# A change to a kernel

A Trainium2 kernel in Tile. Each change is traced through the code before it is run; then its result is given, and at the end why.

## The inputs

From the reference program:

~~~python
D_MODEL = 1024
BATCH = 1
SEQ = 512
DEPTH = 2
CHUNK = 64
Q_BLOCK = 128
ROPE_THETA = 10000.0
NORM_EPS = 1e-6
F32 = jnp.float32
SSM_HEAD_DIM = 64
SSM_HEADS = D_MODEL // SSM_HEAD_DIM
SSM_INNER = SSM_HEADS * SSM_HEAD_DIM
SSM_STATE = 128
SSM_GROUPS = 2
CONV_WIDTH = 4
SSM_CONV_CH = SSM_INNER + 2 * SSM_GROUPS * SSM_STATE
DIFF_HEAD_DIM = 64
DIFF_HEADS = D_MODEL // (2 * DIFF_HEAD_DIM)
DIFF_WIDTH = DIFF_HEADS * 2 * DIFF_HEAD_DIM
EVEN_SIZES = (SSM_INNER, SSM_CONV_CH, SSM_HEADS, DIFF_WIDTH, DIFF_WIDTH, DIFF_WIDTH)
EVEN_IN = SSM_INNER + SSM_CONV_CH + SSM_HEADS + 3 * DIFF_WIDTH
EVEN_MIX = SSM_INNER + DIFF_WIDTH
S5_WIDTH = D_MODEL // 2
S5_GROUP = 16
S5_GROUPS = S5_WIDTH // S5_GROUP
S5_STATE = 64
MLA_HEADS = 8
MLA_NOPE = 64
MLA_ROPE = 32
MLA_V = 64
MLA_Q_RANK = 384
MLA_KV_RANK = 256
MLA_WIDTH = MLA_HEADS * MLA_V
ODD_SIZES = (S5_WIDTH, MLA_Q_RANK, MLA_KV_RANK, MLA_ROPE)
ODD_IN = S5_WIDTH + MLA_Q_RANK + MLA_KV_RANK + MLA_ROPE
~~~

The reference program's inputs, by name, type and shape:

~~~text
x: float32 [1, 512, 1024]
positions: int32 [1, 512]
norm_mix: float32 [2, 1024]
ev_w_in: float32 [1, 1024, 5648]
ev_conv_w: float32 [1, 4, 1536]
ev_conv_b: float32 [1, 1536]
ev_dt_bias: float32 [1, 16]
ev_a_log: float32 [1, 16]
ev_d_skip: float32 [1, 16]
ev_gate_norm: float32 [1, 1024]
ev_lambdas: float32 [1, 4, 64]
ev_subln: float32 [1, 128]
ev_w_out: float32 [1, 2048, 1024]
od_w_in: float32 [1, 1024, 1184]
od_lam_re: float32 [1, 32, 64]
od_lam_im: float32 [1, 32, 64]
od_log_step: float32 [1, 32]
od_b_re: float32 [1, 32, 64, 16]
od_b_im: float32 [1, 32, 64, 16]
od_c_re: float32 [1, 32, 16, 64]
od_c_im: float32 [1, 32, 16, 64]
od_d_skip: float32 [1, 512]
od_w_glu: float32 [1, 512, 512]
od_b_glu: float32 [1, 512]
od_q_norm: float32 [1, 384]
od_w_uq: float32 [1, 384, 768]
od_kv_norm: float32 [1, 256]
od_w_ukv: float32 [1, 256, 1024]
od_w_out: float32 [1, 1024, 1024]
norm_ffn: float32 [2, 1024]
ffn_gate: float32 [2, 1024, 2816]
ffn_up: float32 [2, 1024, 2816]
ffn_down: float32 [2, 2816, 1024]
norm_final: float32 [1024]
~~~

## The kernel

This version passes the check below. Parts that the changes do not touch are left out, as marked.

~~~python
import math
from contextlib import ExitStack
import numpy as np
import concourse.bass as bass
import concourse.tile as tile
from concourse import mybir
from concourse._compat import with_exitstack
F32 = mybir.dt.float32
F32R = mybir.dt.float32r
BF16 = mybir.dt.bfloat16
I32 = mybir.dt.int32
AF = mybir.ActivationFunctionType
# ... lines 13 to 15 left out
P = 128
T = 512
# ... lines 18 to 98 left out
def _bc(ap, shape, axis):
    return ap.unsqueeze(axis).broadcast_to(shape)
class Trunk:
# ... lines 102 to 107 left out
    def pool(self, ctx, name, bufs=1, space=None):
# ... lines 109 to 119 left out
    def ps(self, tag):
        return self.t(self.pp[tag], [P, T], tag)
# ... lines 122 to 204 left out
        held, self.held = self.held, None
        for evac, ps in held:
            evac(ps)
    def drive(self, items):
        us = [x for x in items if isinstance(x, dict)]
        nxt = {id(u): v for u, v in zip(us, us[1:])}
        seen = set()
        for u in us:
            if u["keep"] is None or u["keep"] not in seen:
                self.left[u["key"]] = self.left.get(u["key"], 0) + 1
            seen.add(u["keep"])
        self.order = list(self.left)
        self.prep(us[0])
        for x in items:
            if isinstance(x, dict):
                if id(x) in nxt:
                    self.prep(nxt[id(x)])
                self.fetch()
                self.compute(x)
            else:
                x()
        self.flush()
# ... lines 227 to 272 left out
    def rstd_tm(self, acc, n, tag="rs", pre=None, scale=1.0):
# ... lines 274 to 288 left out
    def rstd_row(self, rtm, dst=None):
        nc = self.nc
        ps = self.sm_tile()
        for b in range(4):
            nc.tensor.matmul(ps[:, b * P:(b + 1) * P], lhsT=rtm[:, b:b + 1].broadcast_to([P, P]), rhs=self.ident,
# ... lines 294 to 326 left out
    def setup(self):
# ... lines 328 to 330 left out
        pad = self.pool(ctx, "pad")
        self.hp = self.pool(ctx, "hp")
        self.xnp = self.pool(ctx, "xnp")
        self.tmp = self.pool(ctx, "tmp")
        self.wraw = self.pool(ctx, "wraw", 2)
        self.whl = self.pool(ctx, "whl", 2)
        nc.gpsimd.memset(self.t(pad, [P, PAD], "pad")[:, 0:1], 0.0)
        self.pp = {n: self.pool(ctx, "ps_" + n, b, PSUM) for n, b in (("mm", 2), ("sc", 2), ("tp", 2), ("po", 2))}
        self.n_unit = 0
        self.raws, self.kept, self.left = {}, {}, {}
        self.queue, self.held = [], None
        self.cst_sb = self.t(cp, [P, NCST], "cst")
        self.par_sb = self.t(cp, [P, NPAR], "par")
        nc.scalar.dma_start(out=self.par_sb, in_=self.a["par"])
        nc.scalar.dma_start(out=self.cst_sb, in_=self.a["cst"])
        self.ident = self.cst("ident")
        self.ones = self.t(cp, [P, P], "ones")
        nc.gpsimd.memset(self.ones, 1.0)
        self.mrow = self.t(cp, [1, P], "mrow", BF16)
        nc.gpsimd.memset(self.mrow[:, 0:64], 1.0)
        nc.gpsimd.memset(self.mrow[:, 64:128], 0.0)
        self.nrow = self.t(cp, [1, 64], "nrow", BF16)
        nc.gpsimd.memset(self.nrow, NEG)
        self.rowb = self.t(cp, [P, 32], "rowb")
        nc.scalar.dma_start(out=self.rowb, in_=self.a["rowp"].broadcast_to([P, 32]))
        self.sel = self.t(cp, [64, 16], "sel", F32R)
        nc.scalar.copy(out=self.sel, in_=self.cst("sel")[0:64, :])
        self.halfpi = self.t(cp, [P, 1], "hpi")
        nc.gpsimd.memset(self.halfpi, math.pi / 2)
        self.h = [self.t(self.hp, [P, T], f"h{i}") for i in range(KD)]
        self.xn = [None] * KD
        nc.sync.dma_start(out=self.h[0], in_=self.a["xt"][0:P, :])
    def load_x(self):
        nc = self.nc
        for i in range(KD):
            if i:
                nc.sync.dma_start(out=self.h[i], in_=self.a["xt"][i * P:(i + 1) * P, :])
            if i == 3:
                self.raws["bc0"] = self.wload("bc0")
        for i in range(KD):
            self.xn[i] = self.split_x(self.xnp, f"x{i}", self.h[i], self.par("nm0", i))
    def first_squares(self, sq):
        nc = self.nc
        for i in range(KD):
            nc.scalar.activation(out=sq[i], in_=self.h[i], func=AF.Square)
            if i % 2:
                nc.vector.tensor_tensor(out=sq[i], in0=sq[i], in1=sq[i - 1], op=ALU.add)
                if i > 1:
                    nc.vector.tensor_tensor(out=sq[i], in0=sq[i], in1=sq[i - 2], op=ALU.add)
        return {"acc": sq[KD - 1]}
    @staticmethod
    def run(gen):
        for _ in gen:
            pass
    def turns(self, f, ang, tmp, w=T, pool=False):
        v = self.nc.vector
        e = self.nc.gpsimd if pool else v
        hi, lo, g, r = tmp
        v.tensor_copy(out=hi, in_=ang)
        hf = hi.bitcast(F32)
        e.tensor_tensor(out=lo, in0=ang, in1=hf, op=ALU.subtract)
        for n, (src, c) in enumerate(((hf, INV2PI[0]), (lo, INV2PI[0]), (hf, INV2PI[1]))):
            yield
            v.tensor_scalar(out=g, in0=src, scalar1=c, scalar2=None, op0=ALU.mult)
            v.tensor_scalar(out=r, in0=g, scalar1=MAGIC, scalar2=MAGIC, op0=ALU.add, op1=ALU.subtract)
            if n == 0:
                e.tensor_tensor(out=f, in0=g, in1=r, op=ALU.subtract)
            else:
                e.tensor_tensor(out=g, in0=g, in1=r, op=ALU.subtract)
                e.tensor_tensor(out=f, in0=f, in1=g, op=ALU.add)
        yield
        v.scalar_tensor_tensor(out=f, in0=lo, scalar=INV2PI[1], in1=f, op0=ALU.mult, op1=ALU.add)
        v.scalar_tensor_tensor(out=f, in0=ang, scalar=INV2PI[2], in1=f, op0=ALU.mult, op1=ALU.add)
        self.wrap(f, r, pool)
    def wrap(self, f, r, pool=False):
        v = self.nc.vector
        e = self.nc.gpsimd if pool else v
        v.tensor_scalar(out=r, in0=f, scalar1=MAGIC, scalar2=MAGIC, op0=ALU.add, op1=ALU.subtract)
        e.tensor_tensor(out=f, in0=f, in1=r, op=ALU.subtract)
        v.tensor_scalar(out=f, in0=f, scalar1=-0.4999999, scalar2=0.4999999, op0=ALU.max, op1=ALU.min)
# ... lines 411 to 419 stand in the diff
        self.sincos(cos, cos, sin, sg, tmp[1])
    def sincos(self, f, cos, sin, sg, tmp):
        nc = self.nc
        nc.scalar.activation(out=sin, in_=f, func=AF.Sin, scale=sg)
        nc.scalar.activation(out=tmp, in_=f, func=AF.Abs)
        nc.scalar.activation(out=cos, in_=tmp, func=AF.Sin, bias=self.halfpi, scale=-2.0 * math.pi)
    def even(self, E):
        nc, a = self.nc, self.a
        V, A, G, PE = nc.vector, nc.scalar, nc.gpsimd, nc.tensor
        ident = self.ident
        xs8 = lambda: self.xn
        ctx = ExitStack()
        sp = ssp = None
        def t2(tag, dt=F32, bufs=None):
            return self.t(sp, [P, T], tag, dt, bufs)
        def sm(tag, w=64, dt=F32, bufs=None):
            return self.t(ssp, [P, w], "s_" + tag, dt, bufs)
        def start():
            nonlocal sp, ssp
            sp, ssp = self.pool(ctx, "ev"), self.pool(ctx, "evs")
            self.load_x()
            self.held = []
        def first_norm():
            E["st"] = self.first_squares([t2(x) for x in ("hs00", "hs01", "hs02", "hs10", "hs11", "hs12", "fx0",
                                                          "fx1")])
            E["mask"] = sm("mask", P)
            nc.sync.dma_start(out=E["mask"], in_=a["mask"])
            self.norm_done(E)
            self.rope = {n: self.t(self.cp, [P, T], "rope_" + n) for n in ("cos", "sin")}
            tq = [t2("qa0", F32R if i == 2 else F32, 2) for i in range(2)]
            tq += [t2("qa1", F32R if i == 0 else F32, 2) for i in range(2)] + [t2("eb1")]
            E["rope"] = self.rope_tables(self.rope["cos"], self.rope["sin"], self.cst("if64"), self.cst("sg64"), tq, True)
        def rope_step():
            next(E["rope"], None)
        def ropes():
            for n in ("cos", "sin"):
                V.tensor_tensor(out=self.rope[n], in0=self.rope[n], in1=E["rbc"], op=ALU.mult)
        def raw_tile():
            return self.t(ssp, [P, T + 4], "qraw", bufs=2)
        def lam():
            lp = sm("lp", 2)
            V.memset(lp, 0.0)
            lam4 = self.par("lam", 0, 4)
            V.tensor_tensor(out=lp[0:64, :], in0=lam4[0:64, 0:4:2], in1=lam4[0:64, 1:4:2], op=ALU.mult)
            psl = self.sm_tile()
            PE.matmul(psl[:, 0:2], lhsT=self.ones, rhs=lp, start=True, stop=True)
            le = sm("le", 2)
            A.activation(out=le, in_=psl[:, 0:2], func=AF.Exp)
            E["nlam"] = sm("nlam", 1)
            V.scalar_tensor_tensor(out=E["nlam"], in0=le[:, 1:2], scalar=-LAM_INIT, in1=le[:, 0:1], op0=ALU.add,
                                   op1=ALU.subtract)
        def ev_dt(_, ps):
            E["dt16"] = t2("eb0")[0:16, :]
            A.copy(out=E["dt16"], in_=ps[:16, :])
            self.later(1, steps1)
            self.later(5, steps2)
            self.later(6, steps3)
        def steps1():
            psd = self.sm_tile()
            for b in range(4):
                PE.transpose(psd[:, b * 16:(b + 1) * 16], E["dt16"][:, b * P:(b + 1) * P], ident[0:16, 0:16])
            xv = sm("xv")
            for b in range(4):
                V.scalar_tensor_tensor(out=xv[:, b * 16:(b + 1) * 16], in0=psd[:, b * 16:(b + 1) * 16],
                                       scalar=E["rtm"][:, b:b + 1], in1=self.rowb[:, 0:16], op0=ALU.mult,
                                       op1=ALU.add)
            e, w, z, z2, pl = (sm(n) for n in ("e", "w", "z", "z2", "pl"))
            V.scalar_tensor_tensor(out=w, in0=xv, scalar=-1.0, in1=xv, op0=ALU.mult, op1=ALU.min)
            A.activation(out=e, in_=w, func=AF.Exp)
            V.tensor_scalar(out=w, in0=e, scalar1=2.0, scalar2=None, op0=ALU.add)
            V.reciprocal(out=w, in_=w)
            V.tensor_tensor(out=z, in0=e, in1=w, op=ALU.mult)
            V.tensor_tensor(out=z2, in0=z, in1=z, op=ALU.mult)
            V.tensor_scalar(out=pl, in0=z2, scalar1=2.0 / 17, scalar2=2.0 / 15, op0=ALU.mult, op1=ALU.add)
            for c in (13, 11, 9, 7, 5, 3, 1):
                V.tensor_tensor(out=pl, in0=pl, in1=z2, op=ALU.mult)
                V.tensor_scalar(out=pl, in0=pl, scalar1=2.0 / c, scalar2=None, op0=ALU.add)
            V.tensor_tensor(out=pl, in0=pl, in1=z, op=ALU.mult)
            dtm = E["dtm"] = sm("dtm")
            V.scalar_tensor_tensor(out=dtm, in0=xv, scalar=0.0, in1=pl, op0=ALU.max, op1=ALU.add)
# ... lines 500 to 583 left out
        def head_decay(h, eb):
            ps = self.ps("sc")
            PE.matmul(ps, lhsT=self.sel[:, h:h + 1].broadcast_to([64, P]), rhs=E["acsr"], start=True, stop=True)
# ... lines 587 to 601 left out
        def pair_out(i, eb, ms):
# ... lines 603 to 607 left out
            for c in range(4):
                for hh in range(2):
                    co = ((2 * i + hh) % 8) * 64
                    PE.matmul(py[hh * 64:hh * 64 + 64, c * P:(c + 1) * P], lhsT=xdt[g][c][:, co:co + 64],
                              rhs=ms[hh][:, c * P:(c + 1) * P], start=True, stop=True)
# ... lines 613 to 640 left out
        W = {}
# ... lines 642 to 711 left out
        def scores(hd, qb):
            (qa, q2), (k1, k2) = qs[hd], ks[hd]
            if qb == 3:
                W["ss", hd] = sm("ss", 8, bufs=2)
            ss = W["ss", hd]
            n = (qb + 1) * P
            qsl = slice(qb * P, (qb + 1) * P)
            nm = sm("nmx", 2, bufs=2)
            pp = W["pp", hd, qb] = [t2(((("md1", "xs7"), ("hs12", "pp1")) if hd > 2 else (("md1", "fx0"), ("fx1", "pp1")))[c][qb % 2])
                                    for c in range(2)]
            for c in range(2):
# ... lines 723 to 726 left out
                A.activation(out=pp[c][:, :n], in_=ps[:, :n], func=AF.Exp, bias=nm[:, c:c + 1],
                             accum_out=ss[:, 2 * qb + c:2 * qb + c + 1])
            rr = sm("rr", 1, bufs=2)
            V.reciprocal(out=rr, in_=ss[:, 2 * qb + 1:2 * qb + 2])
            V.scalar_tensor_tensor(out=rr, in0=ss[:, 2 * qb:2 * qb + 1], scalar=E["nlam"], in1=rr, op0=ALU.mult,
                                   op1=ALU.mult)
            V.scalar_tensor_tensor(out=pp[0][:, :n], in0=pp[1][:, :n], scalar=rr, in1=pp[0][:, :n], op0=ALU.mult,
                                   op1=ALU.add)
        def flip(hd, qb):
            n = (qb + 1) * P
            pp = W["pp", hd, qb]
            tp = self.sm_tile()
            for kb in range(qb + 1):
                PE.transpose(tp[:, kb * P:(kb + 1) * P], pp[0][:, kb * P:(kb + 1) * P], ident)
            pt = W["pt", hd, qb] = t2(("eb1", "hs11")[qb % 2])
            A.copy(out=pt[:, :n], in_=tp[:, :n])
        def attend(hd, qb):
            if qb == 3:
                W["po", hd] = self.ps("po")
                W["sq", hd] = sm("sq", 4, bufs=2)
            po, s2, pt = W["po", hd], W["sq", hd], W["pt", hd, qb]
            qsl = slice(qb * P, (qb + 1) * P)
            for kb in range(qb + 1):
                o = (kb % 2) * 256 + (hd % 2) * P
                PE.matmul(po[:, qsl], lhsT=pt[:, kb * P:(kb + 1) * P], rhs=vt[hd - hd % 2 + kb // 2][:, o:o + P],
                          start=kb == 0, stop=kb == qb)
            junk = sm("junk", P)
            A.activation(out=junk[:, 0:P], in_=po[:, qsl], func=AF.Square, accum_out=s2[:, qb:qb + 1])
            if qb > 0:
                return
            ss = W["ss", hd]
# ... lines 758 to 766 left out
            o = W["o", hd] = t2("eb0")
            V.tensor_tensor(out=o.rearrange("p (b d) -> p b d", b=4), in0=po.rearrange("p (b d) -> p b d", b=4),
                            in1=_bc(fac, [P, 4, P], 2), op=ALU.mult)
        def attend_end(hd):
            o = W["o", hd]
# ... lines 772 to 794 left out
        items = [start] + self.units("dt", 1, xs8, ev_dt, tags=mt) + [first_norm]
        items += self.units("bc", 4, xs8, ev_xbc, 1, tags=mt, j0=8)
        rs = rope_step
        items += ux[:2] + [L(bc_work, 0), rs] + ux[2:3] + [rs] + ux[3:4] + [L(bc_work, 1), rs]
        items += ux[4:5] + [rs, mask_rows] + self.weave(ux[5:], [L(make_xdt, 0, 0), rs] + [L(make_xdt, 0, c) for c in (1, 2, 3)])
# ... lines 800 to 807 left out
        for hd in range(8):
            for qb in (3, 2, 1, 0):
                steps.append((hd, qb))
# ... lines 811 to 858 left out
        items, j0 = [], 0
# ... lines 860 to 922 left out
    def finish(self, hf):
# ... lines 924 to 932 left out
        r = self.rsqrt_small(ms, 2, "rs")
# ... lines 934 to 961 left out
    def s5_prep(self, sp, tp):
# ... lines 963 to 1032 left out
        S["tt"], S["rc"], S["rs"] = [None] * 4, [None] * 4, [None] * 4
# ... lines 1034 to 1053 left out
        for Q in range(4):
            q0 = 4 * Q
            e = [self.t(tp, [P, 4, 4, 32], f"p_e{ri}") for ri in range(2)]
            cx = [self.t(sp, [P, 4, 5, 32], f"cx{ri}{Q}") for ri in range(2)]
            for x in e + cx:
                V.memset(x, 0.0)
            yield from expand(e, lambda j: co[:, 0, j, q0:q0 + 4], lambda j: co[:, 1, j, q0:q0 + 4], 4,
                   [raw[:, 0, q0:q0 + 4, :], raw[:, 1, q0:q0 + 4, :]], False)
            yield
            yield from expand(cx, lambda j: pw[:, 0, j, q0:q0 + 4], lambda j: pw[:, 1, j, q0:q0 + 4], 5,
                   [raw[:, 2, q0:q0 + 4, :], raw[:, 3, q0:q0 + 4, :]], True)
            yield
            for ri in range(2):
                ps = self.sm_tile()
                for q in range(4):
                    PE.transpose(ps[:, q * P:(q + 1) * P], e[ri][:, q].rearrange("p i c -> p (i c)"), self.ident)
                S["b"][ri][Q] = self.t(sp, [P, T], f"b{ri}{Q}")
                A.copy(out=S["b"][ri][Q], in_=ps)
                S["cx"][ri][Q] = cx[ri]
            pk = self.sm_tile()
            for ri in range(2):
                for q in range(4):
                    PE.matmul(pk[32 * q:32 * q + 32, 0:P], lhsT=e[ri][:, q, 3, :],
                              rhs=cx[ri][:, q, 0:4, :].rearrange("p j c -> p (j c)"), start=ri == 0, stop=ri == 1)
            tt = S["tt"][Q] = self.t(sp, [P, 4, P], f"tt{Q}")
            G.memset(tt, 0.0)
            for i in range(4):
                for q in range(4):
                    A.copy(out=tt[32 * i:32 * i + 32, q, 32 * i:P], in_=pk[32 * q:32 * q + 32, 0:P - 32 * i])
            yield
            c_, s_ = self.t(sp, [P, 4, P], f"rc{Q}"), self.t(sp, [P, 4, P], f"rs{Q}")
            ci = _bc(cidx, [P, 4, P], 1)
            V.tensor_tensor(out=s_, in0=_bc(f4h.bitcast(F32)[:, q0:q0 + 4], [P, 4, P], 2), in1=ci, op=ALU.mult)
            V.tensor_scalar(out=c_, in0=s_, scalar1=MAGIC, scalar2=MAGIC, op0=ALU.add, op1=ALU.subtract)
            V.tensor_tensor(out=s_, in0=s_, in1=c_, op=ALU.subtract)
            V.tensor_tensor(out=c_, in0=_bc(f4l[:, q0:q0 + 4], [P, 4, P], 2), in1=ci, op=ALU.mult)
            V.tensor_tensor(out=c_, in0=c_, in1=s_, op=ALU.add)
            self.wrap(c_, s_)
            yield
            rt = self.t(tp, [P, 4, P], "p_rt")
            A.activation(out=s_, in_=c_, func=AF.Sin, scale=2.0 * math.pi)
            A.activation(out=rt, in_=c_, func=AF.Abs)
            A.activation(out=c_, in_=rt, func=AF.Sin, bias=self.halfpi, scale=-2.0 * math.pi)
            S["rc"][Q], S["rs"][Q] = c_, s_
            yield
        self.rope = {n: self.t(self.cp, [P, T], "rope_" + n) for n in ("cos", "sin")}
        b4 = raw.rearrange("p a q h -> p (a q h)")
        tq = [x.rearrange("p a b c -> p (a b c)") for x in e]
        tq += [self.t(tp, [P, 4, P], "p_rt", F32R).rearrange("p a b -> p (a b)"), b4[:, 0:T], b4[:, T:2 * T]]
        yield from self.rope_tables(self.rope["cos"], self.rope["sin"], self.cst("if32"), self.cst("sg32"), tq)
    def odd(self, E):
        nc, a = self.nc, self.a
        V, A, G, PE = nc.vector, nc.scalar, nc.gpsimd, nc.tensor
        ident = self.ident
        xs8 = lambda: self.xn
        ctx = ExitStack()
        sp = None
        def start():
            nonlocal sp
            sp = self.pool(ctx, "od")
            self.dram = self.pool(ctx, "swap", space=bass.MemoryType.DRAM)
            self.norm_done(E)
        def t2(tag, dt=F32, bufs=None, shape=None):
            return self.t(sp, shape or [P, T], tag, dt, bufs)
        def t5(tag, dt=F32):
            return self.t(E["s5p"], [P, T], tag, dt)
        u4, yf = [None] * 4, [None] * 4
        def ev_u(Q, ps):
            us = t2("us", bufs=2)
            V.tensor_tensor(out=us.rearrange("p (i c) -> p i c", i=4), in0=ps.rearrange("p (c i) -> p i c", i=4),
                            in1=E["rbc"].rearrange("p (c i) -> p i c", i=4), op=ALU.mult)
            u4[Q] = t2(f"u4{Q}", shape=[P, 4, P])
            self.regroup(u4[Q], us)
        def v4(x):
            return x.rearrange("p (q c) -> p q c", q=4)[:, :, 0:P - 1]
        def s5a(Q):
            S = self.s5
            pb = [self.ps("po") for _ in range(2)]
            for ri in range(2):
                for q in range(4):
                    PE.matmul(pb[ri][:, q * P:(q + 1) * P], lhsT=S["b"][ri][Q][:, q * P:(q + 1) * P],
                              rhs=u4[Q][:, q, :], start=True, stop=True)
# ... lines 1136 to 1142 stand in the diff
            V.tensor_tensor(out=t[1], in0=pb[1], in1=s_, op=ALU.mult)
            V.tensor_tensor(out=t[2], in0=pb[1], in1=c_, op=ALU.mult)
            V.tensor_tensor(out=t[3], in0=pb[0], in1=s_, op=ALU.mult)
            self.padd(t[0], t[0], t[1])
            self.padd(t[2], t[2], t[3], ALU.subtract)
            yield
            for q in range(4):
                for x in (t[0], t[2]):
                    V.tensor_tensor_scan(x[:, q * P:(q + 1) * P],
                                         S["r4"][:, 4 * Q + q:4 * Q + q + 1].broadcast_to([P, P]),
                                         x[:, q * P:(q + 1) * P], 0.0, op0=ALU.mult, op1=ALU.add)
            yield
            if Q == 1:
                hr, hi = (t5(f"b{ri}0").rearrange("p (q c) -> p q c", q=4) for ri in range(2))
            elif Q == 3:
                hr, hi = (t2(f"t{ri}", shape=[P, 4, P]) for ri in range(2))
            else:
                hr, hi = t2("hr", shape=[P, 4, P]), t2("hi", shape=[P, 4, P])
            G.memset(hr[:, :, 0:1], 0.0)
            G.memset(hi[:, :, 0:1], 0.0)
            V.tensor_tensor(out=hr[:, :, 1:P], in0=v4(t[0]), in1=v4(c_), op=ALU.mult)
            G.tensor_tensor(out=v4(t[1]), in0=v4(t[2]), in1=v4(s_), op=ALU.mult)
            V.tensor_tensor(out=hi[:, :, 1:P], in0=v4(t[2]), in1=v4(c_), op=ALU.mult)
            G.tensor_tensor(out=v4(t[3]), in0=v4(t[0]), in1=v4(s_), op=ALU.mult)
            V.tensor_tensor(out=hr[:, :, 1:P], in0=hr[:, :, 1:P], in1=v4(t[1]), op=ALU.subtract)
            G.tensor_tensor(out=hi[:, :, 1:P], in0=hi[:, :, 1:P], in1=v4(t[3]), op=ALU.add)
            yield
            ps = self.ps("sc")
            for q in range(4):
                o = ps[:, q * P:(q + 1) * P]
                PE.matmul(o, lhsT=S["tt"][Q][:, q, :], rhs=u4[Q][:, q, :], start=True, stop=False)
                PE.matmul(o, lhsT=S["cx"][0][Q][:, q, 1:5, :].rearrange("p j c -> p (j c)"), rhs=hr[:, q, :],
                          start=False, stop=False)
                PE.matmul(o, lhsT=S["cx"][1][Q][:, q, 1:5, :].rearrange("p j c -> p (j c)"), rhs=hi[:, q, :],
                          start=False, stop=True)
            yy = t2("us", bufs=2)
            for q in range(4):
                sl = slice(q * P, (q + 1) * P)
                V.scalar_tensor_tensor(out=yy[:, sl], in0=u4[Q][:, q, :], scalar=self.par("d4", 4 * Q + q),
                                       in1=ps[:, sl], op0=ALU.mult, op1=ALU.add)
            A.activation(out=yy, in_=yy, func=AF.Gelu_apprx_tanh)
            yf[Q] = t2(f"yf{Q}")
            self.regroup(yf[Q].rearrange("p (j c) -> p j c", j=4), yy)
        cq, ck = [None] * 3, [None] * 2
        sq_, sk_ = {"acc": None}, {"acc": None}
        def ev_c(lst, tag, st_, gain):
            def f_(j, ps):
                lst[j] = self.split_x(sp, f"{tag}{j}", ps, self.par(gain, j))
                if tag == "cq":
                    self.stat_add(st_, ps, sp, "scq")
                else:
                    self.stat_add(st_, ps)
            return f_
        def rot(raw, n, dst):
            sw = t2("hi")
            V.stream_shuffle(out=sw[0:n], in_=raw[0:n], mask=[(k + 16) % 32 for k in range(32)])
            G.tensor_tensor(out=dst, in0=raw[0:n], in1=self.rope["cos"][0:n], op=ALU.mult)
            V.tensor_tensor(out=sw[0:n], in0=sw[0:n], in1=self.rope["sin"][0:n], op=ALU.mult)
            G.tensor_tensor(out=dst, in0=dst, in1=sw[0:n], op=ALU.add)
        def ev_kr(_, ps):
            x = t2("us", bufs=2)[0:32, :]
            V.tensor_tensor(out=x, in0=ps[0:32, :], in1=E["rbc"][0:32, :], op=ALU.mult)
            E["krot"] = t5("cx10")[0:32, :]
            rot(x, 32, E["krot"])
        def rows_k():
            E["rk"] = self.rstd_tm(sk_["acc"], 256, "rk", E["rtm"])
        def rows_k2():
            E["rkb"] = self.rstd_row(E["rk"], self.t(self.stp, [P, T], "sacc"))
        def rows_q():
            E["rq"] = self.rstd_tm(sq_["acc"], 384, "rq", E["rtm"], 96.0 ** -0.5)
        def rows_q2():
            E["rqb"] = self.rstd_row(E["rq"], t2("scq"))
        vt = [None] * 4
        def values(hi, lo):
            for b in range(4):
                ps = self.ps("sc")
                bs = slice(b * P, (b + 1) * P)
                for k in range(2):
                    PE.matmul(ps, lhsT=ck[k][0][:, bs], rhs=hi[:, k, :], start=k == 0, stop=False)
                    PE.matmul(ps, lhsT=ck[k][1][:, bs], rhs=hi[:, k, :], start=False, stop=False)
                    PE.matmul(ps, lhsT=ck[k][0][:, bs], rhs=lo[:, k, :], start=False, stop=k == 1)
                vt[b] = t5(f"b0{b}")
                A.activation(out=vt[b], in_=ps, func=AF.Identity, scale=E["rk"][:, b:b + 1])
        qr, qk = [None, None], [None] * 4
        def ev_qr(half):
            def f_(ps):
                x = t2("us", bufs=2)
                V.tensor_tensor(out=x, in0=ps, in1=E["rqb"], op=ALU.mult)
                qr[half] = t5(f"tt{2 + half}")
                rot(x, P, qr[half])
            return f_
        def ev_qk(m, n):
            def f_(ps):
                if qk[m] is None:
                    qk[m] = [None, None]
                if m < 2:
                    x = [t5(f"{('b1', 'rc')[n]}{2 * (m % 2) + hh}") for hh in range(2)]
                    for hh in range(2):
                        A.dma_start(out=x[hh][96:100, :], in_=a["cmask"][4 * n:4 * n + 4, :])
                else:
                    x = qk[m - 2][n]
                qk[m][n] = x
                for hh in range(2):
                    rw = slice(64 * hh, 64 * hh + 64)
                    V.tensor_tensor(out=x[hh][0:64, :], in0=ps[rw, :], in1=E[("rqb", "rkb")[n]][rw, :], op=ALU.mult)
                    h4 = (2 * m + hh) % 4
                    src = qr[m // 2][32 * h4:32 * h4 + 32, :] if n == 0 else E["krot"]
                    A.copy(out=x[hh][64:96, :], in_=src)
            return f_
        yd = [None] * 4
        W = {}
        def scores(m, qb):
            n = (qb + 1) * P
            nm, ss, rr = (self.t(self.stp, [P, 2], x, bufs=2) for x in ("nmx", "ssum", "rsum"))
            pp = W["pp", m, qb] = [t5(f"rs{2 * (qb % 2) + hh}") for hh in range(2)]
            for hh in range(2):
                ps = self.ps("sc")
                PE.matmul(ps[:, :n], lhsT=qk[m][0][hh][0:100, qb * P:(qb + 1) * P],
                          rhs=qk[m][1][hh][0:100, :n], start=True, stop=True)
                V.tensor_reduce(out=nm[:, hh:hh + 1], in_=ps[:, :n], axis=AX.X, op=ALU.max, negate=True)
                A.activation(out=pp[hh][:, :n], in_=ps[:, :n], func=AF.Exp, bias=nm[:, hh:hh + 1],
                             accum_out=ss[:, hh:hh + 1])
            V.reciprocal(out=rr, in_=ss)
            V.tensor_scalar(out=pp[0][:, :n], in0=pp[0][:, :n], scalar1=rr[:, 0:1], scalar2=None, op0=ALU.mult)
            A.mul(out=pp[1][:, :n], in_=pp[1][:, :n], mul=rr[:, 1:2])
        def flip(m, qb):
            n = (qb + 1) * P
            pp = W["pp", m, qb]
            pt = W["pt", m, qb] = [t5(f"tt{hh}") if qb % 2 else t2(f"u4{hh}") for hh in range(2)]
            for hh in range(2):
                tp = self.sm_tile()
                for kb in range(qb + 1):
                    PE.transpose(tp[:, kb * P:(kb + 1) * P], pp[hh][:, kb * P:(kb + 1) * P], ident)
                (A.copy if hh else V.tensor_copy)(out=pt[hh][:, :n], in_=tp[:, :n])
        def attend(m, qb):
            if qb == 3:
                W["po", m] = self.ps("po")
            po, pt = W["po", m], W["pt", m, qb]
            for kb in range(qb + 1):
                for hh in range(2):
                    h = 2 * m + hh
                    PE.matmul(po[64 * hh:64 * hh + 64, qb * P:(qb + 1) * P], lhsT=vt[kb][:, 64 * h:64 * h + 64],
                              rhs=pt[hh][:, kb * P:(kb + 1) * P], start=kb == 0, stop=kb == qb)
            if qb:
                return
            hi, lo = (t5(f"cx{n}{3 - m}", F32R) for n in range(2))
            A.copy(out=hi, in_=po)
            V.tensor_tensor(out=lo, in0=po, in1=hi.bitcast(F32), op=ALU.subtract)
            yd[m] = (hi, lo)
        yh, yc = [None] * 4, [None] * 4
        def y_split(Q):
            yh[Q] = self.split_x(self.xnp, f"x{Q}", yf[Q], None)
        def ev_glu(j, ps):
            sg = t2("us", bufs=2)
            A.activation(out=sg, in_=ps, func=AF.Sigmoid, bias=self.par("bglu", j))
            V.tensor_tensor(out=sg, in0=sg, in1=yf[j], op=ALU.mult)
            hi, lo = t2(f"t{j}", F32R), t2(("hr", "hi", "u42", "u43")[j], F32R)
            perm = sg.rearrange("p (i c) -> p c i", i=4)
            hv, lv = (x.rearrange("p (c i) -> p c i", i=4) for x in (hi, lo))
            A.copy(out=hv, in_=perm)
            V.tensor_tensor(out=lv, in0=perm, in1=hv.bitcast(F32), op=ALU.subtract)
            yc[j] = (hi, lo)
        def ev_oc(j, ps):
            V.tensor_tensor(out=self.h[j], in0=self.h[j], in1=ps, op=ALU.add)
        st2 = E["st2"] = {"acc": None}
        def ev_od(j, ps):
            V.tensor_tensor(out=self.h[j], in0=self.h[j], in1=ps, op=ALU.add)
            self.norm_in(j, st2, "nf1")
        L = lambda f, *x: (lambda *y: f(*x, *y))
        mt = ("mm", "sc")
        uu = self.units("u", 4, xs8, ev_u, tags=mt)
        uck = self.units("ck", 2, xs8, ev_c(ck, "ck", sk_, "kn"))
        ec = ev_c(cq, "cq", sq_, "qn")
        ucq = self.units("cq", 2, xs8, ec) + [self.unit("cr", 0, xs8, L(ec, 2))]
        ukr = [self.unit("cr", 1, xs8, L(ev_kr, 0))]
        lq, lk = lambda: cq, lambda: ck
        def uqr(half):
            return self.unit(("vq", "qn0")[half], (1, 4)[half], lq, ev_qr(half))
        def uqk(m):
            return [self.unit(f"qn{m - m % 2}", 2 * (m % 2) + n, (lq, lk)[n], ev_qk(m, n)) for n in range(2)]
        uv = self.unit("vq", 0, None, None, body=values)
        gens = {}
        def s5(*Qs):
            def f_():
                for Q in Qs:
                    if Q not in gens:
                        gens[Q] = s5a(Q)
                    next(gens[Q], None)
            return f_
        items = [start] + uu[:3] + [s5(0), uu[3], s5(0), uck[0], s5(1, 0), uck[1], lambda: self.later(2, rows_k, rows_k2),
                                    s5(1), ucq[0], s5(1), s5(0), ucq[1], s5(2), ucq[2], s5(2, 1),
                                    lambda: self.later(1, rows_q)]
        qk0, qk1 = uqk(0), uqk(1)
        items += ukr + [s5(3, 2), uv, s5(3, 2), qk0[1], qk1[1], rows_q2, uqr(0), s5(3), qk0[0], s5(3), qk1[0], uqr(1)]
        steps = [(m, qb) for m in range(4) for qb in (3, 2, 1, 0)]
        def stage(n):
            def f_():
                if n % 2 == 0 and 0 <= n - 4 < 16:
                    attend(*steps[n - 4])
                    attend(*steps[n - 3])
                if 0 <= n - 2 < 16:
                    flip(*steps[n - 2])
                if n < 16:
                    scores(*steps[n])
            return f_
        ug = self.units("gl", 4, lambda: yh, ev_glu, 4)
        uc = self.units("yc", 8, lambda: yc, ev_oc, 4)
        at = [stage(n) for n in range(19)]
        items += [L(y_split, Q) for Q in range(4)] + ug + at[:4]
        items += self.weave(uqk(2), at[4:8])
        items += self.weave(uc[:3] + uqk(3), at[8:12])
        items += self.weave(uc[3:], at[12:])
        items += self.units("yd", 8, lambda: yd, ev_od, 4)
        items += [self.flush, ctx.close]
        return items
@with_exitstack
def tile_trunk(ctx, tc, a, out):
    k = Trunk(ctx, tc, a, out)
    k.setup()
    E0, E1, E2, E3 = {}, {}, {}, {}
    c2, c3, c4 = ExitStack(), ExitStack(), ExitStack()
    def open_s5():
        E2["s5p"] = k.pool(c2, "s5")
        E2["prep"] = k.s5_prep(E2["s5p"], k.pool(c3, "s5t"))
        E1["st"] = E0["st2"]
    def back():
        next(E2["prep"], None)
    def close_s5t():
        for _ in E2["prep"]:
            pass
        c3.close()
        E2["st"] = E1["st2"]
    def open_fin():
        c2.close()
        k.finp = k.pool(c4, "fin")
        k.otm = k.t(k.finp, [P, 4, D], "otm")
        E3["st"] = E2["st2"]
# ... lines 1380 to 1386 stand in the diff
def pack(i):
    i = {k: np.asarray(v) for k, v in i.items()}
    f = np.float32
    par = np.zeros((P, NPAR), f)
    def put(n, v):
        o, w = PAR[n]
        par[:v.shape[0], o:o + w] = v
    put("nm0", _cols(i["norm_mix"][0]))
    put("nm1", _cols(i["norm_mix"][1]))
    put("nf0", _cols(i["norm_ffn"][0]))
    put("nf1", _cols(i["norm_ffn"][1]))
    put("nfin", _cols(i["norm_final"]))
    put("gn", _cols(i["ev_gate_norm"][0]))
    put("cw", _cols(i["ev_conv_w"][0]))
    put("cb", _cols(i["ev_conv_b"][0]))
    put("dsk", _cols(np.repeat(i["ev_d_skip"][0], 64)))
    put("sub", _cols(i["ev_subln"][0]))
    put("lam", i["ev_lambdas"][0].T)
    put("qn", _cols(i["od_q_norm"][0]))
    put("kn", _cols(i["od_kv_norm"][0]))
    put("bglu", _cols(i["od_b_glu"][0]))
    put("lre", _cols(i["od_lam_re"][0]))
    put("lim", _cols(i["od_lam_im"][0]))
    put("lst", _cols(np.repeat(i["od_log_step"][0], 64)))
    put("d4", np.tile(i["od_d_skip"][0].reshape(16, 32).T, (4, 1)))
    cst = np.zeros((P, NCST), f)
    def putc(n, v):
        o, w = CST[n]
        cst[:, o:o + w] = v
    r = np.arange(P)
    putc("ident", np.eye(P))
    mask = (r[:, None] <= r[None, :]).astype(f)
    cidx = np.ascontiguousarray(np.broadcast_to(r[None, :], (P, P))).astype(f)
    if64 = (10000.0 ** (-np.arange(32) * (2.0 / 64))).astype(f)
    if32 = (10000.0 ** (-np.arange(16) * (2.0 / 32))).astype(f)
    putc("if64", if64[r % 32][:, None])
    putc("if32", if32[r % 16][:, None])
    tp = f(2.0 * math.pi)
    putc("sg64", np.where(r % 64 < 32, -tp, tp)[:, None])
    putc("sg32", np.where(r % 32 < 16, -tp, tp)[:, None])
    cm = np.zeros((8, T), f)
    for b in range(4):
        cm[b, P * b:P * b + 64] = 1.0
        cm[4 + b, P * b + 64:P * b + P] = NEG
    putc("sel", (r[:, None] % 32 == np.arange(16)[None, :]) & (r[:, None] < 64))
    rowp = np.concatenate([i["ev_dt_bias"][0], i["ev_a_log"][0]])[None, :]
    bc = np.concatenate([_t16(i["od_b_re"][0]), _t16(i["od_b_im"][0]),
                         _t16(i["od_c_re"][0].transpose(0, 2, 1)), _t16(i["od_c_im"][0].transpose(0, 2, 1))], axis=1)
    arrays = {"xt": i["x"][0].T, "positions": i["positions"], "par": par, "cst": cst, "mask": mask, "cidx": cidx,
              "rowp": rowp, "s5bc": bc, "cmask": cm}
    mats = {n: i[n][0] for n in ("ev_w_in", "ev_w_out", "od_w_in", "od_w_glu", "od_w_uq", "od_w_ukv", "od_w_out")}
    for n in ("ffn_gate", "ffn_up", "ffn_down"):
        mats[n + "0"], mats[n + "1"] = i[n]
    flat = {}
    for f_, parts in CHUNKS.values():
        flat.setdefault(f_, []).append(np.concatenate(
            [mats[n][k0 * P:(k0 + nk) * P, cc].reshape(nk, P, -1).transpose(1, 0, 2).reshape(P, -1)
             for n, k0, nk, cc in parts], axis=1).ravel())
    for f_, v in flat.items():
        arrays[f_] = np.concatenate(v)
    return {k: np.ascontiguousarray(v) for k, v in arrays.items()}
def _t16(v):
    return v.reshape(16, P, 16).transpose(1, 0, 2).reshape(P, 256)
def kernel(**inputs):
    import concourse.bacc as _bacc
    import concourse.tile as _tile
    from concourse.bass_utils import run_bass_kernel_spmd as _run
    arrays = pack(inputs)
    nc = _bacc.Bacc("TRN2", target_bir_lowering=False, num_devices=1, dynamic_dma_scratch_size=1024)
    aps, feed = {}, {}
    for n, v in arrays.items():
        feed[f"in_{n}_dram"] = v
        aps[n] = nc.dram_tensor(f"in_{n}_dram", v.shape, mybir.dt.from_np(v.dtype), kind="ExternalInput").ap()
    out = nc.dram_tensor("out_0_dram", (T, D), F32, kind="ExternalOutput").ap()
    with _tile.TileContext(nc) as tc:
        tile_trunk(tc, aps, out)
    r = _run(nc, [feed], core_ids=[0])
    return r.results[0]["out_0_dram"].reshape(1, T, D)
~~~

## The check

Each version is built for the chip and then run in the instruction-level simulator with its race detector on. The run must end, and the outputs must be finite and agree with the reference within bounds. A version can fail by a data race, a semaphore race, a deadlock, NaN or inf, wrong values, a read of memory that it has not written, or a refusal by the build. The simulator fills memory that was never written with NaN and refuses most reads of bytes that still belong to an earlier tile. Tile gives a tile its slot at its first write; tiles of one tag take their slots in the order in which the code first writes them, while other ready work may be reordered; a deadlock over slots is found when the kernel is built.

## Change 1, to the kernel above

~~~diff
--- before.py
+++ after.py
@@ -411,9 +411,9 @@
     def rope_tables(self, cos, sin, invf, sg, tmp, pool=False):
         nc = self.nc
         posi = tmp[0].bitcast(I32)
-        self.tc.keep_in_program_order(nc.scalar.dma_start(out=posi, in_=self.a["positions"].broadcast_to([P, T])))
+        nc.scalar.dma_start(out=posi, in_=self.a["positions"].broadcast_to([P, T]))
         ang = tmp[1]
-        self.tc.keep_in_program_order(nc.vector.tensor_copy(out=ang, in_=posi))
+        nc.vector.tensor_copy(out=ang, in_=posi)
         nc.vector.tensor_scalar(out=ang, in0=ang, scalar1=invf, scalar2=None, op0=ALU.mult)
         yield from self.turns(cos, ang, tmp[2:5] + [tmp[0]], T, pool)
         yield
@@ -1136,7 +1136,7 @@
             c_, s_ = (S[n][Q].rearrange("p q c -> p (q c)") for n in ("rc", "rs"))
             t = [t2(x, F32R if Q == 1 else F32) if Q < 3 else t5(x)
                  for x in (("t0", "t1", "t2", "t3"), ("cq1h", "cq1l", "cq2h", "cq2l"), ("t0", "t1", "t2", "t3"),
-                           ("rc0", "rs0", "rc1", "rs1"))[Q]]
+                           ("tt0", "rs0", "tt1", "rs1"))[Q]]
             if Q == 1:
                 t = [x.bitcast(F32) for x in t]
             V.tensor_tensor(out=t[0], in0=pb[0], in1=c_, op=ALU.mult)
@@ -1380,7 +1380,8 @@
     items = k.even(E0) + [open_s5] + k.ffn(0, E1, "nm1", back) + [close_s5t]
     items += k.odd(E2) + [open_fin] + k.ffn(1, E3, "nfin")
     k.fin = [[], []]
-    k.drive(items)
+    with tc.manual_schedule():
+        k.drive(items)
     c4.close()
 def _cols(v):
     return np.ascontiguousarray(np.asarray(v).reshape(-1, P).T)
~~~

### Trace

1. The hunks in order.
 - `rope_tables`: two `keep_in_program_order` wrappers go. The positions DMA into `tmp[0]` and the copy into `tmp[1]` stay.
 - `s5a`, Q = 3: `t[0]` and `t[2]` move from tags `rc0`, `rc1` to `tt0`, `tt1` of the `s5` pool. `rs0`, `rs1` stay, and the shape is [P, T] fp32 as before.
 - `tile_trunk`: `k.drive(items)` runs inside `tc.manual_schedule()`. By its name, and with the ordering wrappers gone, the scheduler no longer reorders, so each engine gets its instructions in program order.

2. Rope hunk. Is the copy still ordered after the DMA? It reads `posi`, which the DMA writes, so Tile's dependency holds. The rest of the chain goes through `ang`. The wrappers only fixed queue position, which program order now supplies.

3. Size of the new tags. `tt{Q}` is [P, 4, P] fp32, 2048 bytes per partition. `t5("tt0")` is [P, T] fp32, also 2048 bytes. Nothing grows. The operands remain SBUF fp32, and `t[0] = pb[0] * c_` has one PSUM input.

4. Run the `s5` calls by hand. `s5a` has three yields, hence four stages: products, scan, hr/hi, matmuls. Write Q:stage.
 - s5(0) gives 0:1, the next s5(0) 0:2, then s5(1,0) 1:1 and 0:3.
 - s5(1) gives 1:2, s5(1) 1:3, s5(0) 0:4, s5(2) 2:1, and s5(2,1) 2:2 and 1:4.
 - After `ukr`: s5(3,2) gives 3:1 and 2:3, then `uv`, then s5(3,2) gives 3:2 and 2:4.
 - Then `qk0[1]`, `qk1[1]`, `rows_q2`, `uqr(0)`, then s5(3) = 3:3, `qk0[0]`, s5(3) = 3:4, `qk1[0]`, `uqr(1)`.

5. Are `tt0` and `tt1` free at 3:1? `S["tt"][0]` is last read at 0:4 and `S["tt"][1]` at 1:4, both earlier. `rs0` is last read at 0:3 and `rs1` at 1:3. The next users of `tt0`/`tt1` are `flip` with odd qb, long after 3:3. The new tags fit program order.

6. What did the old tags do? `ev_qk(0, 1)` takes `t5("rc0")`, `t5("rc1")` at `qk0[1]`, before 3:3 reads `t[0]` and `t[2]`. In program order that would have been a wait on later work, and the tag move removes it. The passing version could let the ready 3:3 work go ahead of the blocked write.

7. Do the other tags reused in this stretch also fit program order?
 - `uv` writes `b00` to `b03`; `S["b"][0][3]` is last read at 3:1, before it.
 - `ev_kr` takes `hi` and `cx10`, last read at 0:4; 2:3 comes after it.
 - `uqr(0)` takes `tt2`, read at 2:4, before. `uqr(1)` takes `tt3`, read at 3:4, before.
 - `qk0[0]` takes `b10`, `b11`, last read by 1:4; `qk1[0]` takes `b12`, `b13`, last read at 3:1.
 - `qk1[1]` has m = 1, n = 1: `f"{('b1', 'rc')[n]}{2 * (m % 2) + hh}"` gives `rc2` and `rc3`. `rc2` is last read at 2:3. `rc3` is `S["rc"][3]`, which is `c_` for Q = 3.

8. Who reads `rc3` last? Stage 3:3: `V.tensor_tensor(out=hr[:, :, 1:P], in0=v4(t[0]), in1=v4(c_), ...)` and the matching `hi` line. These are emitted at the s5(3) after `uqr(0)`, which follows `qk1[1]`. The s5 pool tag has one slot, since `t5` passes no bufs and `k.pool(c2, "s5")` defaults to 1.

9. Follow it. At `qk1[1]`, `A.dma_start(out=x[1][96:100, :], ...)` is the new `rc3` tile's first write and needs the old tile released. The release depends on the two V instructions of 3:3. The evacuation `V.tensor_tensor(out=x[1][0:64, :], ...)` writes the same new tile and stands before those two on the VectorE queue. The Trainium skill's PSUM page makes the VectorE queue strict FIFO, so the evacuation waits for instructions behind it. That closes a cycle, in whichever form the builder meets it.

10. Could the evacuation come later than the unit? `compute` is left out. A lag of one unit puts it at `uqr(0)`, still before 3:3; only a longer lag would escape. The printed `held` lines show `held` set to None after release, which points to immediate evacuation otherwise.

11. Weighing. The tag move cures `rc0`/`rc1`, but `rc3` has the same inversion and is left in place. With reordering off, a deadlock over that slot is expected at build, ahead of any numeric result. The open points are the exact meaning of `manual_schedule` and the unseen `compute`. The forecast is deadlock.

Verdict before the run: it deadlocks (chance of passing: 15 in 100).

### Result

The version deadlocked.

~~~text
DeadlockException: Deadlock detected!
Tile rc3_1588_8420 (needed by I-8422, InstDMACopy from kernel.py::1241) is waiting for a slot of tag 'rc3' of pool 's5' (bufs=1); all of that tag's slots are held by rc3_1417_7546.
If the tiles on a line above must be live at the same time, raise bufs= for their tag or give some of them another tag.
  line 1462, in kernel: with _tile.TileContext(nc) as tc:
~~~

## Trying a fix

Step 9 found it: `rc3_1588_8420`, wanted by I-8422 (`InstDMACopy`, kernel.py::1241), is the `qk1[1]` tile; `rc3_1417_7546` holds the `s5` slot (bufs=1) until 3:3. Inside `manual_schedule`, 3:3 must precede `qk1[1]`; moving its call keeps pool size and tags.

~~~diff
--- before.py
+++ after.py
@@ -1334,5 +1334,5 @@
                                     lambda: self.later(1, rows_q)]
         qk0, qk1 = uqk(0), uqk(1)
-        items += ukr + [s5(3, 2), uv, s5(3, 2), qk0[1], qk1[1], rows_q2, uqr(0), s5(3), qk0[0], s5(3), qk1[0], uqr(1)]
+        items += ukr + [s5(3, 2), uv, s5(3, 2), qk0[1], s5(3), qk1[1], rows_q2, uqr(0), qk0[0], s5(3), qk1[0], uqr(1)]
         steps = [(m, qb) for m in range(4) for qb in (3, 2, 1, 0)]
         def stage(n):
~~~

Stage 3:3 now reads `rc3` before `qk1[1]` claims it. Its own `t0` and `t1` are free after 2:3, and 3:4 still precedes `uqr(1)`, which takes `tt3`. The order of the units is unchanged, and no tile is added. The other printed reuses in `odd` fit program order. The remaining risk is a second inversion in left-out lines, mainly the second `ffn`, which the build may not have reached. Chance of passing: 77 in 100.

The patched version passed the check.

The pass confirms that moving 3:3 ahead of `qk1[1]` clears the slot and that no second deadlock was hidden; the patched version was not run on a chip. The patch cures the fault for the check. It gives up having `qk1[1]`, `rows_q2` and `uqr(0)` between 3:2 and 3:3. "3:3 must precede `qk1[1]`" holds only while both share the one slot of `rc3`: another free tag in `ev_qk`, or a second slot for `rc3` if the pool has room, is another place to mend.

## Why change 1 failed

A tag with bufs=1 gives its slot to a new tile only after the old tile's last use, here a read. Under `tc.manual_schedule()` the written order stands on each engine, so here that use, on VectorE, must be written before VectorE's own write of the new tile, the evacuation. The same items line stands in the passing kernel. There, without `manual_schedule`, ready 3:3 work could be ordered ahead of the blocked write.

On a chip. The build stops while the instructions are being ordered, so no program exists and nothing reaches a chip.

The trace in hindsight. The forecast was right, and by the real cause; steps 8 and 9 decided it. The stage counts in step 4 and the last reads in steps 5 and 7 recount correctly.

Step 1's meaning of `manual_schedule` and step 6's account of the passing version rested on the name and on unseen builder behaviour. Step 10 rested on the left-out `compute`. The result settles that reordering did not rescue the slot and that whatever evacuation lag there is did not avoid the deadlock; the exact lag remains unprinted. The patched version moved one stage call and passed, which agrees with step 9 and with step 7's finding that the other printed reuses fit.

To carry over. When a change fixes instruction order with `manual_schedule`, check every reused tag, including those the diff leaves alone: with bufs=1 the old tile's last use, read or write, must not depend on an instruction that waits for the new tile's slot, nor be written behind such an instruction on its engine. With more bufs the same holds once all the slots of the tag are taken: at least one tile that holds one must have a last use that is not behind such a wait.
